# A change to a kernel

A Trainium2 kernel in raw Bass. Each change is traced through the code before it is run; then its result is given, and at the end why.

## The inputs

From the reference program:

~~~python
D_MODEL = 1024
BATCH = 1
SEQ = 512
DEPTH = 1
DEC_BATCH = 8
DEC_SEQ = 1
PAST_LEN = 1024
PAGE_SIZE = 128
N_META = 16
NORM_EPS = 1e-6
RW_HEAD = 64
RW_DIM = D_MODEL // 2
RW_HEADS = RW_DIM // RW_HEAD
W_LORA = 64
A_LORA = 64
G_LORA = 128
RW_PROJ = 3 * RW_DIM + W_LORA + A_LORA + G_LORA
RW_LN_EPS = 64e-5
DA_DK = 64
DA_DV = 2 * DA_DK
DA_DIM = D_MODEL // 2
DA_HEADS = DA_DIM // DA_DV
DA_QK = DA_HEADS * 2 * DA_DK
DA_V = DA_HEADS * DA_DV
Q_BLOCK = 128
IN_WIDTH = RW_PROJ + 2 * DA_QK + DA_V + 2 * D_MODEL
N_KEYS = 128
N_EXPERTS = N_KEYS * N_KEYS
PEER_HEADS = 8
PEER_TOPK = 16
PEER_DQ = 256
PEER_DHALF = PEER_DQ // 2
PEER_BLOCK = 256
kernel_name = "rwkv7_diffattn_peer_hybrid_step"
F32 = jnp.float32
~~~

The reference program's inputs, by name, type and shape:

~~~text
x_prompt: float32 [1, 512, 1024]
x_sample: float32 [8, 1, 1024]
cache_k: float32 [1, 80, 128, 4, 2, 64]
cache_v: float32 [1, 80, 128, 4, 128]
state_wkv: float32 [1, 8, 8, 64, 64]
state_shift: float32 [1, 8, 1792]
page_table: int32 [8, 8]
meta: float32 [16, 1024]
norm1_g: float32 [1, 1024]
w_in: float32 [1, 1024, 5376]
rw_mu: float32 [1, 1792]
rw_w0: float32 [1, 512]
rw_w2: float32 [1, 64, 512]
rw_a0: float32 [1, 512]
rw_a2: float32 [1, 64, 512]
rw_g2: float32 [1, 128, 512]
rw_kk: float32 [1, 512]
rw_ka: float32 [1, 512]
rw_rk: float32 [1, 8, 64]
rw_ln_g: float32 [1, 512]
rw_ln_b: float32 [1, 512]
w_rw_br: float32 [1, 512, 1024]
da_qn_g: float32 [1, 64]
da_kn_g: float32 [1, 64]
da_lam: float32 [1, 4, 64]
da_subln_g: float32 [1, 128]
w_da_br: float32 [1, 512, 1024]
w_out: float32 [1, 1024, 1024]
norm2_g: float32 [1, 1024]
peer_wq: float32 [1, 1024, 2048]
peer_subkeys: float32 [1, 2, 128, 128]
peer_u: float32 [1, 16384, 1024]
peer_v: float32 [1, 16384, 1024]
~~~

## The kernel

This version passes the check below. Parts that the changes do not touch are left out, as marked.

~~~python
import math
from contextlib import ExitStack
import concourse.bass as bass
from concourse import mybir
F32 = mybir.dt.float32
F32R = mybir.dt.float32r
U32 = mybir.dt.uint32
I32 = mybir.dt.int32
ALU = mybir.AluOpType
ACT = mybir.ActivationFunctionType
AX = mybir.AxisListType
P = 128
D = 1024
KD = D // P
META, SEQ, DEC = 16, 512, 8
NP_ = META + SEQ
T = NP_ + DEC
TQ = SEQ + DEC
TT = 5
SPARSE = 128
DT = TQ - SPARSE
# ... lines 22 to 31 left out
HA, DV = 4, 128
PAGE, NPAGE, PAST = 128, 8, 1024
HC = 2 * HA
PH, TOPK, KEYS = 8, 16, 128
# ... lines 36 to 49 left out
        self.nc, self.name, self.ctx, self.sems, self.place = nc, name, ExitStack(), [], {}
# ... lines 51 to 55 left out
        for sem in self.sems:
            self.nc.sync.sem_clear(sem)
    def sb(self, name, shape, dt=F32):
        self.place[name] = -(-self.nc.sbuf_base // 32) * 32
        return self.ctx.enter_context(self.nc.sbuf_tensor(f"{self.name}_{name}", shape, dt))
    def over(self, name, shape, dt, other, stage):
        return self.nc.alloc_sbuf_tensor_at(f"{self.name}_{name}", shape, dt, offset=stage.place[other])
    def ps(self, name, shape, dt=F32):
        return self.ctx.enter_context(self.nc.psum_tensor(f"{self.name}_{name}", shape, dt))
    def sem(self, name):
        self.sems.append(self.ctx.enter_context(self.nc.semaphore(f"{self.name}_{name}")))
        return self.sems[-1]
# ... lines 68 to 70 left out
    def __init__(self, eng, sem, i=None, per=0):
        self.eng, self.sem, self.n, self.i, self.per = eng, sem, 0, i, per
# ... lines 73 to 81 left out
def sc(nc):
    return nc.scalar.activation
# ... lines 84 to 90 left out
        rows = s.sb("rows", [P, P])
# ... lines 92 to 98 left out
        blk = s.block()
# ... lines 100 to 176 left out
        def _(act):
            act.wait_ge(dots, 2)
            sc(nc)(ls[:, :], ls[:, :], ACT.Exp).then_inc(exps, 1)
        @blk.tensor
        def _(pe):
            pe.wait_ge(params, 16 * nload)
            pe.wait_ge(made, 1)
            nc.tensor.transpose(pt[:, 0:NPAR], rows[0:NPAR, :], c["ident"][0:NPAR, 0:NPAR]).then_inc(turned, 1)
# ... lines 185 to 189 left out
        rows, turned, copied = s.sem("rows"), s.sem("turned"), s.sem("copied")
        blk = s.block()
        xp, xs, me = ins["x_prompt"][0], ins["x_sample"][:, 0, :], ins["meta"]
        @blk.sync
        def _(sp):
            sp.dma_start(xt[0:META, 0, :], me).then_inc(rows, 16)
            sp.dma_start(xt[META:P, 0, :], xp[0:P - META, :]).then_inc(rows, 16)
            sp.dma_start(xt[:, 1:4, :], xp[P - META:4 * P - META, :].rearrange("(j p) d -> p j d", p=P)).then_inc(rows, 16)
            sp.dma_start(xt[0:META, 4, :], xp[4 * P - META:SEQ, :]).then_inc(rows, 16)
            sp.dma_start(xt[META:META + DEC, 4, :], xs).then_inc(rows, 16)
        @blk.tensor
        def _(pe):
            pe.wait_ge(rows, 5 * 16)
            for n in range(2 * TT):
                j, half = n // 2, n % 2
                w = min(P, T - P * j)
                if n >= 4:
                    pe.wait_ge(copied, n - 3)
                for q in range(4):
                    last = nc.tensor.transpose(pt[n % 4][:, q, 0:w], xt[0:w, j, (4 * half + q) * P:(4 * half + q + 1) * P],
                                               c["ident"][0:w, 0:w])
                last.then_inc(turned, 1)
        @blk.vector
        def _(dve):
            for n in range(2 * TT):
                j, half = n // 2, n % 2
                w = min(P, T - P * j)
                dve.wait_ge(turned, n + 1)
                nc.vector.tensor_copy(xT[:, 4 * half:4 * half + 4, j * P:j * P + w], pt[n % 4][:, :, 0:w]).then_inc(copied, 1)
def channel_norm(nc, name, c, src, x0, n, gcol, dst, rs=None):
    h = n // 2
    with Stage(nc, name) as s:
# ... lines 222 to 225 left out
        blk = s.block()
        @blk.scalar
        def _(act):
            for k in range(KD):
                sc(nc)(sq[:, k, :], src[:, k, x0:x0 + n], ACT.Square).then_inc(squared, 1)
            act.wait_ge(summed, 1)
            sc(nc)(rs.rearrange("p (a b) -> p a b", a=2), ms[:, :, 0:h], ACT.Sqrt, bias=c["eps"][:, 0:1],
                   scale=1.0 / D).then_inc(rooted, 1)
        @blk.tensor
        def _(pe):
            for k in range(KD):
                pe.wait_ge(squared, k + 1)
                for a in range(2):
                    last = nc.tensor.matmul(ms[:, a, 0:h], c["ones"][:, :], sq[:, k, a * h:a * h + h],
                                            start=(k == 0), stop=(k == KD - 1))
            last.then_inc(summed, 1)
        @blk.vector
        def _(dve):
            dve.wait_ge(rooted, 1)
            nc.vector.reciprocal(rs, rs).then_inc(inv, 1)
            dve.wait_ge(inv, 1)
            for k in range(KD if dst is not None else 0):
                nc.vector.scalar_tensor_tensor(out=dst[:, k, :], in0=src[:, k, x0:x0 + n],
                                               scalar=c["par"][:, gcol + k:gcol + k + 1], in1=rs,
                                               op0=ALU.mult, op1=ALU.mult)
# ... lines 251 to 255 left out
def project_and_prepare(nc, ins, c, xT, xn, xh, xl, rs, proj, mix, rw, gscr, outs):
# ... lines 257 to 262 left out
    with Stage(nc, "front") as s:
# ... lines 264 to 267 left out
        at = 0
# ... lines 269 to 282 left out
        (normed, xhigh, xlow, highs, lows, done, out, prev, loras, shifted, step, low, kkp, bon) = (
            s.sem(n) for n in ("normed", "xhigh", "xlow", "highs", "lows", "done", "out", "prev", "loras", "shifted", "step", "low",
                               "kkp", "bon"))
        sht_made, sht_taken, lora, sig, kks, root, inv, kb, united, lasts, tok, bons, bonused, g_made, g_taken, stored = (
            s.sem(n) for n in ("sht_made", "sht_taken", "lora", "sig", "kks", "root", "inv", "kb", "united", "lasts", "tok", "bons", "bonused",
                               "g_made", "g_taken", "stored"))
        blk = s.block()
# ... lines 290 to 294 left out
        def _(sp):
# ... lines 296 to 300 left out
            def keep(g):
                sp.wait_ge(out, NR + g + 1)
                sp.dma_start(gscr[:, g, :], gst[g % 2][:, :]).then_inc(gstored[g % 2], 16)
# ... lines 304 to 529 left out
def rwkv_chunks(nc, c, proj, rw, yT, outs, scratch):
    NL = len(LEVELS)
    G = 3
    assert NCH % G == 0
    with Stage(nc, "chunk") as s:
        W = [P, RB, C]
# ... lines 536 to 541 left out
        eP, eN, eA, W0, U, S = (s.sb(n, W) for n in ("eP", "eN", "eA", "W0", "U", "S"))
        srow = W0
        at, bt, kt, rt, vc, AkT, RbT, RkT, XT, V, Bt, Kt = (
# ... lines 545 to 550 left out
        first = [0, 8, 0]
        low = [8, 12, 0]
        expd, prodb, turned, final, stored, group, stated = (
            s.sem(n) for n in ("expd", "prodb", "turned", "final", "stored", "group", "stated"))
        dsem, prod, asem = ([s.sem(f"{n}{k}") for k in range(G)] for n in ("dsem", "prod", "asem"))
        SCALED, MASKED_ = 5, 5 + 2 + (NL - 1) + 2 + 4
        D = MASKED_ + 3 * (NL - 1) - 1
        PR = 1 + 2 * (NL - 1)
        DB, PB = 7, 4
        blk = s.block()
# ... lines 561 to 591 left out
                    nc.tensor.matmul(out[0:32, 0, 0:1], c["ones"][:, 0:32], c["ones"][:, 0:1], start=True, stop=True)
# ... lines 593 to 696 left out
        def _(sp):
            sp.wait_ge(final, 1)
            for e in range(2):
                dst = outs["wkv_prompt"][0, 0].rearrange("(m e) v k -> e v m k", e=2)
                sp.dma_start(dst[e], srow[64 * e:64 * e + 64, :, :]).then_inc(stored, 16)
            sp.wait_ge(stored, 32)
def project_and_finish(nc, ins, c, xh, xl, proj, mix, rw, yT, yo, v_tok, outs, scr, rows_out):
# ... lines 704 to 710 left out
    with Stage(nc, "join") as s:
# ... lines 712 to 726 left out
        G = {"k": slice(0, 8), "q": slice(32, 40), "o": slice(64, 72)}
        acc = [s.ps(f"acc{b}", [P, 2, 512]) for b in range(2)]
        pm = s.ps("pm", [P, 4, 512])
        one, sums = pm[:, 0:2, :], pm[:, 2:4, :]
        loaded = [s.sem(f"loaded{b}") for b in range(2)]
        highs, lows, done, out = (s.sem(n) for n in ("highs", "lows", "done", "out"))
        step, dec, turned, rows, state, there, back, gath, again, yturn, ytaken, stored = (
# ... lines 734 to 737 left out
        blk = s.block()
# ... lines 739 to 744 left out
        def _(sp):
# ... lines 746 to 753 left out
            def store(prompt, sample, x, rest, sem):
                sp.dma_start(prompt[0:SEQ, :].rearrange("(j p) d -> p j d", p=P), x[:, 0:4, :]).then_inc(sem, 16)
                sp.dma_start(prompt[SEQ:NP_, :], rest[0:META, :]).then_inc(sem, 16)
                sp.dma_start(sample, rest[META:META + DEC, :]).then_inc(sem, 16)
# ... lines 758 to 790 left out
        def _(pe):
# ... lines 792 to 815 left out
            def scale(g, m, *free):
# ... lines 817 to 826 left out
                    last = nc.tensor.transpose(one[:, 0, m * DEC:(m + 1) * DEC], yr[:, m * P:(m + 1) * P], c["ident"][0:DEC, 0:DEC])
# ... lines 828 to 883 left out
                    last = nc.tensor.transpose(pm[0:DEC, q % 4, m * P:(m + 1) * P], vt[:, q, m, :], c["ident"][:, :])
# ... lines 885 to 899 left out
        def _(act):
# ... lines 901 to 915 left out
            def root(g):
# ... lines 917 to 920 left out
                bias, scale = {"k": (c["eps"][G[g], 0:1], 1.0 / 64), "q": (c["eps"][G[g], 2:3], 1.0),
# ... lines 922 to 955 left out
        def _(dve):
            chain = Chain(dve, step)
            W = [P, HV, N]
# ... lines 959 to 1050 left out
def attend_prompt(nc, ins, c, proj, v_tok, oT, past, rows_out):
    WM = NP_
    with Stage(nc, "att") as s:
        dist = s.sb("dist", [P, WM])
        S = [[s.sb(f"S{b}{e}", [P, WM]) for e in range(2)] for b in range(2)]
        A = s.sb("A", [P, WM])
# ... lines 1057 to 1061 left out
        built, scored, biased, expd, mixed, turned, copied, summed, taken, step = (
            s.sem(n) for n in ("built", "scored", "biased", "expd", "mixed", "turned", "copied", "summed", "taken", "step"))
        blk = s.block()
# ... lines 1065 to 1067 left out
        blocks = lambda i: [(j, P if j <= i else META) for j in range(i + 2)]
        @blk.sync
        def _(sp):
            sp.dma_start(past["pages"][:, :], ins["page_table"].rearrange("b n -> (b n)").unsqueeze(0)).then_inc(ptab, 16)
            sp.wait_ge(ptab, 16)
            for b in range(2):
                load_pages(sp, past["ck"], past["pages"], b * NPAGE, past["K"][b], fetched)
            sp.wait_ge(fetched, 16 * 2 * NPAGE)
            sp.wait_ge(rows_out, 16 * 4)
        @blk.gpsimd
        def _(pool):
            nc.gpsimd.iota(dist[:, :], pattern=[[-1, WM]], base=META + 3 * P, channel_multiplier=1,
                           allow_small_or_imprecise_dtypes=True).then_inc(built, 1)
            pool.wait_ge(built, 1)
            nc.gpsimd.affine_select(out=dist[:, :], in_=dist[:, :], compare_op=ALU.is_ge, fill=MASKED, base=META + 3 * P,
                                    pattern=[[-1, WM]], channel_multiplier=1).then_inc(built, 1)
# ... lines 1084 to 1104 left out
                    last = nc.tensor.transpose(pT[0:w, j, :], A[:, j * P:j * P + w], c["ident"][:, :])
# ... lines 1106 to 1162 left out
def attend_sample(nc, c, proj, oT, past, vnew):
    zs = PAD + NP_
    with Stage(nc, "dec") as s:
        K, V, vn, pages = (past[n] for n in ("K", "V", "vn", "pages"))
        Q = s.sb("Q", [P, DEC, 512])
        bias = s.sb("bias", [P, NPAGE, 2, HA])
        Sc = s.sb("Sc", [P, NPAGE, 2, HA])
        rows = s.sb("rows", [HC, PAST + 1])
# ... lines 1171 to 1175 left out
        at = s.sb("at", [P, NPAGE, HA])
# ... lines 1177 to 1189 left out
        blk = s.block()
# ... lines 1191 to 1198 left out
        def _(sp):
            for b in range(2):
                sp.sem_inc(kin[b], 16 * NPAGE)
            with sp.Fori(1, DEC // 2) as i:
                for b in range(2):
                    sp.wait_ge(kfree[b], i)
                    load_pages(sp, past["ck"], pages, i * (2 * NPAGE) + b * NPAGE, K[b], kin[b])
# ... lines 1206 to 1221 left out
        def _(pe):
# ... lines 1223 to 1229 left out
                    last = nc.tensor.matmul(pQ[b % 2][:, h * P:(h + 1) * P], q, c["ident"][:, :], start=True, stop=True)
# ... lines 1231 to 1233 left out
                last = nc.tensor.matmul(pN[0:HC, b:b + 1], qk[:, b, :, :].rearrange("p e h -> p (e h)"), c["ones"][:, 0:1],
                                        start=True, stop=True)
            last.then_inc(newd, 1)
            def turn(i, off):
                pe.wait_ge(sdone, i * 2 + (off + 1))
                for pg in range(NPAGE):
                    last = nc.tensor.transpose(pR[:, pg * P:(pg + 1) * P], Sc[:, pg, :, :].rearrange("p e h -> p (e h)"), c["ident"][:, :])
                last.then_inc(turned, 1)
# ... lines 1242 to 1270 left out
        def _(act):
# ... lines 1272 to 1287 left out
            def keep(i, off):
                b = off % 2
                act.wait_ge(summed, i * 2 + (off + 1))
                sc(nc)(orow[:, bass.ds(i * 2 + off, 1), :], pO[:, :].unsqueeze(1), ACT.Copy).then_inc(kept, 1)
                act.sem_inc(vfree[b], 1)
            def first(i, off):
# ... lines 1294 to 1305 left out
        def _(dve):
# ... lines 1307 to 1341 left out
            def scale(i, off, n):
# ... lines 1343 to 1346 left out
            def first(i, off):
# ... lines 1348 to 1365 left out
def merge_branches(nc, ins, c, mix, gates, gscr, xT, mixed):
# ... lines 1367 to 1371 left out
    A = [m if m < 2 else 2 * m for m in range(KD)]
    B = [m + 2 if m < 2 else 2 * m + 1 for m in range(KD)]
    O = [NT + j for j in range(KD)]
    with Stage(nc, "close") as s:
# ... lines 1376 to 1384 left out
        highs, lows, done, taken, gates_in = (s.sem(n) for n in ("highs", "lows", "done", "taken", "gates_in"))
# ... lines 1386 to 1389 left out
        blk = s.block()
        g = PCOL["da_subln_g"]
        @blk.sync
        def _(sp):
# ... lines 1394 to 1405 left out
            for h in range(2):
                for b in (0, KD):
                    rows = slice(b + 4 * h, b + 4 * h + 4)
# ... lines 1409 to 1440 left out
                    last = nc.tensor.matmul(nb[:, a, 0:H], c["ones"][:, :], sq[j % 2][:, a * H:a * H + H],
                                            start=(j == 0), stop=(j == KD - 1))
# ... lines 1443 to 1573 left out
def split_columns(nc, c, x, hi, lo, xs):
    with Stage(nc, "split") as s:
        pt = [s.ps(f"pt{b}", [P, 4, P]) for b in range(2)]
        cut, turned = s.sem("cut"), s.sem("turned")
        blk = s.block()
        @blk.tensor
        def _(pe):
            for b in range(2):
                for q in range(4):
                    last = nc.tensor.transpose(pt[b][:, q, :], x[:, 4 * b + q, DT:TQ], c["ident"][:, :])
                last.then_inc(turned, 1)
        @blk.scalar
        def _(act):
            for k in range(KD):
                sc(nc)(hi[:, k, :], x[:, k, 0:DT], ACT.Copy).then_inc(cut, 1)
            for b in range(2):
                act.wait_ge(turned, b + 1)
                sc(nc)(xs[:, b * 512:(b + 1) * 512], pt[b][:, :, :].rearrange("p q d -> p (q d)"), ACT.Copy)
        @blk.vector
        def _(dve):
# ... lines 1594 to 1604 stand in the diff
    wv = ins["peer_wq"][0].rearrange("(c p) n -> p c n", p=P)
    uv = ins["peer_u"][0].rearrange("(a b) d -> a b d", b=KEYS)
    with Stage(nc, "pick") as s:
        wt = [s.sb(f"w{b}", [P, KD, P]) for b in range(2)]
        kr = s.sb("kr", [P, 2, P])
        kT = s.sb("kT", [P, 2, P])
        qT = s.sb("qT", [P, 2, TQ])
        S = [s.sb(f"S{g}", [P, TT * 2, KEYS])[0:w] for g in range(2)]
        S2 = [s.sb(f"S2{b}", [P, KEYS])[0:w] for b in range(2)]
# ... lines 1614 to 1626 left out
        U = [s.sb(f"U{b}", [P, D]) for b in range(2)]
        UT = [s.sb(f"UT{b}", [P, KD, P]) for b in range(2)]
        hid = [s.sb(f"hid{b}", [P, DT]) for b in range(2)]
        acc = s.ps("acc", [P, 2, 512])
        pS = s.ps("pS", [P, 12, KEYS])
        pU = s.ps("pU", [P, 2, 4, P])
        pH = s.ps("pH", [P, 512])
        (keys, kturn, kcop, scored, copied, step, halved, paired, matched, looked, shifted, expd, chosen, turned, taken) = (
            s.sem(n) for n in ("keys", "kturn", "kcop", "scored", "copied", "step", "halved", "paired", "matched", "looked",
                               "shifted", "expd", "chosen", "turned", "taken"))
        loaded, done, u_in, kept = ([s.sem(f"{n}{e}") for e in range(2)] for n in ("loaded", "done", "u_in", "kept"))
# ... lines 1638 to 1643 stand in the diff
                if h:
                    sp.wait_ge(done[e], h)
                sp.dma_start(wt[e][:, :, :], wv[:, :, (2 * h + e) * P:(2 * h + e + 1) * P]).then_inc(loaded[e], 16)
            def table(n):
                if n >= 2:
                    sp.wait_ge(u_turned, 2 * (n - 1))
                sp.dma_start(U[n % 2][:, :], uv[:, n, :]).then_inc(u_in[n % 2], 16)
            def keep(n):
                sp.wait_ge(gelued, n + 1)
                sp.dma_start(hscr[:, n, :], hid[n % 2][:, :]).then_inc(kept[n % 2], 16)
            sp.dma_start(kr[:, :, :], ins["peer_subkeys"][0].rearrange("c k d -> k c d")).then_inc(keys, 16)
            table(0)
            for e in range(2):
# ... lines 1657 to 1675 stand in the diff
                pe.wait_ge(u_in[n % 2], 16 * (n // 2 + 1))
                for a in range(2):
                    if n:
                        pe.wait_ge(cut, 2 * n - 1 + a)
                    for k in range(4):
                        last = nc.tensor.transpose(pU[:, a, k, :], U[n % 2][:, (4 * a + k) * P:(4 * a + k + 1) * P], c["ident"][:, :])
                    last.then_inc(u_turned, 1)
            def hidden_of(n):
                pe.wait_ge(cut, 2 * n + 2)
                if n:
                    pe.wait_ge(gelued, n)
                for k in range(KD):
                    last = nc.tensor.matmul(pH[:, 0:DT], UT[n % 2][:, k, :], xn[:, k, 0:DT], start=(k == 0), stop=(k == KD - 1))
                last.then_inc(hidden, 1)
            def query(h, e):
# ... lines 1691 to 1697 left out
                last.then_inc(done[e], 1)
# ... lines 1699 to 1704 left out
                                                start=True, stop=True)
                last.then_inc(scored, 1)
            pe.wait_ge(keys, 16)
            for e in range(2):
                last = nc.tensor.transpose(pS[:, e, :], kr[:, e, :], c["ident"][:, :])
# ... lines 1710 to 1725 stand in the diff
                    last = nc.tensor.transpose(pS[:, q * NJ + j, 0:WD], ex[0:WD, j, q, :, :].rearrange("p h k -> p (h k)"),
                                               c["ident"][0:WD, 0:WD])
            last.then_inc(turned, 1)
        @blk.scalar
        def _(act):
            def cut_table(n):
                for a in range(2):
                    act.wait_ge(u_turned, 2 * n + a + 1)
                    if n >= 2:
                        act.wait_ge(hidden, n - 1)
                    sc(nc)(UT[n % 2][:, 4 * a:4 * a + 4, :], pU[:, a, :, :], ACT.Copy).then_inc(cut, 1)
            def gelu(n):
                act.wait_ge(hidden, n + 1)
                if n >= 2:
                    act.wait_ge(kept[n % 2], 16 * (n // 2))
                sc(nc)(hid[n % 2][:, :], pH[:, 0:DT], ACT.Gelu).then_inc(gelued, 1)
            def query(h, e):
                act.wait_ge(done[e], h + 1)
                if h:
                    act.wait_ge(scored, h)
                sc(nc)(halves3(qT[:, e:e + 1, :]), acc[:, :, 0:h2], ACT.Copy).then_inc(queried, 1)
            def score(h):
                act.wait_ge(scored, h + 1)
                act.wait_ge(halved, h + 1)
                sc(nc)(S[h % 2][:, :, :], pS[0:w, 0:2 * TT, :], ACT.Copy).then_inc(copied, 1)
            act.wait_ge(kturn, 1)
# ... lines 1752 to 1767 stand in the diff
            for q in range(3):
                sc(nc)(eT[:, q, :].rearrange("p (j t) -> p j t", j=NJ), pS[:, q * NJ:(q + 1) * NJ, 0:WD], ACT.Copy).then_inc(taken, 1)
        @blk.gpsimd
        def _(pool):
            def pairs(i, off):
                g = off % 2
                pool.wait_ge(halved, i * 2 + (off + 3))
                nc.gpsimd.tensor_tensor(cand[g][:, :, :, :], v[g][:, :, 0, :].unsqueeze(3).to_broadcast([w, TT, TOPK, TOPK]),
                                        v[g][:, :, 1, :].unsqueeze(2).to_broadcast([w, TT, TOPK, TOPK]), ALU.add).then_inc(paired, 1)
# ... lines 1777 to 1792 left out
        def _(dve):
            chain = Chain(dve, step)
            dve.sem_inc(halved, 2)
# ... lines 1796 to 1821 left out
            for h in range(PH):
# ... lines 1823 to 1836 left out
                iota = c["iota"][0:w, 0:TOPK].unsqueeze(1).to_broadcast([w, TT * TOPK, TOPK])
                for e in range(2):
                    pick = rf[:, e, :, :].rearrange("p j a -> p (j a)").unsqueeze(2).to_broadcast([w, TT * TOPK, TOPK])
                    nc.vector.tensor_tensor(one[e][:, :, :, :].rearrange("p j a b -> p (j a) b"), pick, iota,
                                            ALU.is_equal).then_inc(matched, 1)
            nc.vector.tensor_tensor(ex[:, :, 2, :, :], best[:, :, :, :], best[:, :, :, 0:1].to_broadcast([w, TT, PH, TOPK]),
                                    ALU.subtract).then_inc(shifted, 1)
            key_indices(PH - 1)
            dve.wait_ge(expd, 1)
            chain(nc.vector.tensor_reduce(z[:, :, :], ex[:, :, 2, :, :], AX.X, ALU.add))
            chain(nc.vector.reciprocal(z[:, :, :], z[:, :, :]))
            nc.vector.tensor_tensor(ex[:, :, 2, :, :], ex[:, :, 2, :, :], z[:, :, :].unsqueeze(3).to_broadcast([w, TT, PH, TOPK]),
                                    ALU.mult).then_inc(chosen, 1)
            flat = lambda q: ex[:, NJ, q, :, :].rearrange("p h k -> p (h k)")
            chain(nc.vector.scalar_tensor_tensor(out=idf[:, :], in0=flat(0), scalar=float(KEYS), in1=flat(1),
                                                 op0=ALU.mult, op1=ALU.add))
# ... lines 1853 to 1960 stand in the diff
    vv = ins["peer_v"][0].rearrange("(a b) d -> a b d", b=KEYS)
    with Stage(nc, "experts") as s:
        U = [s.sb(f"U{b}", [P, 2, D]) for b in range(2)]
        V = [s.sb(f"V{b}", [P, 2, D]) for b in range(2)]
        M = [s.sb(f"M{b}", [P, 2, DT]) for b in range(2)]
        UH = [s.sb(f"UH{e}", [P, KD, P], F32R) for e in range(2)]
        UL = [s.sb(f"UL{e}", [P, KD, P], F32R) for e in range(2)]
        VH = [s.sb(f"VH{b}", [P, 2, D], F32R) for b in range(2)]
        VL = [s.sb(f"VL{b}", [P, 2, D], F32R) for b in range(2)]
        G = [s.sb(f"G{e}", [P, DT]) for e in range(2)]
# ... lines 1971 to 1973 left out
        hid = s.sb("hid", [P, K])
        pU = [s.ps(f"pU{a}", [P, 4, P]) for a in range(2)]
        pH = [s.ps(f"pH{a}", [P, 512]) for a in range(2)]
        pV = [s.ps(f"pV{a}", [P, 512]) for a in range(4)]
        u_in, v_in, m_in = ([s.sem(f"{n}{b}") for b in range(2)] for n in ("u_in", "v_in", "m_in"))
        landed = [s.sem(f"landed{n}") for n in range(SLOTS)]
        turned, u_hi, u_lo, hidden, gelued, gated, g_hi, g_lo, v_hi, v_lo, summed, added = (
            s.sem(n) for n in ("turned", "u_hi", "u_lo", "hidden", "gelued", "gated", "g_hi", "g_lo", "v_hi", "v_lo",
                               "summed", "added"))
        spent, own = s.sem("spent"), s.sem("own")
        blk = s.block()
# ... lines 1985 to 1996 left out
        def schedule(eng, first, body, tail, between=None):
# ... lines 1998 to 2015 left out
        def load(sp, q):
            k = q.b
            at = bass.ds(q.count(2, 0), 2)
# ... lines 2019 to 2034 left out
        def _(sp):
            schedule(sp, lambda: (load(sp, Pair(0)), load(sp, Pair(1))), lambda p, q, r: load(sp, r), lambda: None)
        def turn(pe, q, st):
            e, a = st // 2, st % 2
            if st == 0:
                pe.wait_ge(u_in[q.b], q.loads())
            if q.after(NE + 1) or st >= 2:
                pe.wait_ge(u_lo, q.ucount(4, st - 1))
            for k in range(4):
                last = nc.tensor.transpose(pU[a][:, k, :], U[q.b][:, e, (4 * a + k) * P:(4 * a + k + 1) * P], c["ident"][:, :])
            last.then_inc(turned, 1)
# ... lines 2046 to 2090 left out
        def gelu(act, q, e):
            act.wait_ge(hidden, q.ucount(2, e + 1))
            if q.after(1):
                act.wait_ge(g_lo, q.count(2, e - 1))
            sc(nc)(G[e][:, :], pH[e][:, 0:DT], ACT.Gelu).then_inc(gelued, 1)
# ... lines 2096 to 2101 left out
        def _(act):
# ... lines 2103 to 2109 left out
            def first():
# ... lines 2111 to 2120 left out
            def between():
                act.wait_ge(spent, K)
                sc(nc)(hid[:, :], hid[:, :], ACT.Gelu).then_inc(own, 1)
# ... lines 2124 to 2133 left out
        def gather(pool, n):
            table = ins["peer_u"] if n < K else ins["peer_v"]
            if n >= SLOTS:
                pool.wait_ge(spent, n - SLOTS + 1)
            nc.gpsimd.indirect_dma_start(row[n % SLOTS], None, table[0],
                                         bass.IndirectOffsetOnAxis(ap=rows_of[:, n % K:n % K + 1], axis=0)).then_inc(landed[n % SLOTS], 16)
        @blk.gpsimd
        def _(pool):
            def all_of(q):
# ... lines 2143 to 2151 stand in the diff
                    gather(pool, n)
            all_of(Pair(NQ - 1))
        def rest_u(dve, q, st):
            e, a = st // 2, st % 2
            dve.wait_ge(u_hi, q.ucount(4, st + 1))
            nc.vector.tensor_tensor(UL[e][:, 4 * a:4 * a + 4, :], pU[a][:, :, :], UH[e][:, 4 * a:4 * a + 4, :].bitcast(F32),
                                    ALU.subtract).then_inc(u_lo, 1)
        def gate(dve, q, e):
            dve.wait_ge(m_in[q.b], q.loads(2))
            if early(q):
                dve.wait_ge(u_in[q.b], q.loads())
# ... lines 2163 to 2165 left out
            else:
                dve.wait_ge(gelued, q.ucount(2, e + 1))
                made = G[e][:, :]
            nc.vector.tensor_tensor(G[e][:, :], made, M[q.b][:, e, :], ALU.mult).then_inc(gated, 1)
        def add(dve, q, n):
            dve.wait_ge(summed, q.count(ND, n + 1))
            nc.vector.tensor_tensor(acc[:, n, 0:DT], pV[n % 4][:, 0:DT], acc[:, n, 0:DT], ALU.add).then_inc(added, 1)
        def use_row(dve, n):
            dve.wait_ge(landed[n % SLOTS], 16 * (n // SLOTS + 1))
            if n < K:
                nc.vector.scalar_tensor_tensor(out=row[n % SLOTS], in0=row[n % SLOTS], scalar=1.0, in1=xs[:, :],
                                               op0=ALU.mult, op1=ALU.mult, accum_out=hid[:, n:n + 1]).then_inc(spent, 1)
            else:
                if n == K:
                    dve.wait_ge(own, 1)
                    nc.vector.tensor_tensor(hid[:, :], hid[:, :], gate_of[:, :], ALU.mult).then_inc(own, 1)
# ... lines 2182 to 2184 left out
                nc.vector.scalar_tensor_tensor(out=ys[:, :], in0=row[n % SLOTS], scalar=hid[:, n - K:n - K + 1], in1=ys[:, :],
                                               op0=ALU.mult, op1=ALU.add).then_inc(spent, 1)
# ... lines 2187 to 2208 left out
STORED = [(j * WD, WD) for j in range(NJ)] + [(DT, SPARSE)]
def store_rows(nc, c, acc, ys, outs):
    with Stage(nc, "store") as s:
        rows = [s.sb(f"rows{b}", [P, D]) for b in range(2)]
        pt = [s.ps(f"pt{b}", [P, 4, P]) for b in range(4)]
        turned, copied, stored = s.sem("turned"), s.sem("copied"), [s.sem(f"stored{b}") for b in range(2)]
        blk = s.block()
        @blk.tensor
        def _(pe):
            for n in range(2 * TT):
                j, half = n // 2, n % 2
                t0, w = STORED[j]
                if n >= 4:
                    pe.wait_ge(copied, n - 3)
                for q in range(4):
                    last = nc.tensor.transpose(pt[n % 4][0:w, q, :], acc[:, 4 * half + q, t0:t0 + w], c["ident"][:, :])
                last.then_inc(turned, 1)
        @blk.vector
        def _(dve):
            for n in range(2 * TT):
                j, half = n // 2, n % 2
                t0, w = STORED[j]
# ... lines 2231 to 2240 left out
        def _(sp):
            for j, (t0, w) in enumerate(STORED):
                sp.wait_ge(copied, 2 * j + 2)
                prompt = min(w, SEQ - t0)
                sp.dma_start(outs["y_prompt"][0, t0:t0 + prompt, :], rows[j % 2][0:prompt, :]).then_inc(stored[j % 2], 16)
            sp.dma_start(outs["y_sample"][:, 0, :], rows[NJ % 2][SPARSE - DEC:SPARSE, :]).then_inc(stored[NJ % 2], 16)
            sp.wait_ge(stored[0], 64)
            sp.wait_ge(stored[1], 32)
def hybrid_step(nc, ins, outs, scr):
    with ExitStack() as whole:
# ... lines 2251 to 2257 left out
        xn = g.sb("xn", [P, KD, T])
        mixed = xn[:, :, 0:TQ]
        acc = xT[:, :, META:T]
        with ExitStack() as inner:
# ... lines 2262 to 2265 left out
            with ExitStack() as mixers:
# ... lines 2267 to 2273 left out
                with ExitStack() as rwkv:
# ... lines 2275 to 2282 left out
                    project_and_finish(nc, ins, c, xh, xl, proj, mix, rw, yT, yo, v_tok, outs, scr, rows_out)
# ... lines 2284 to 2286 left out
                        "pages": m.sb("pages", [1, DEC * NPAGE], I32),
                        "ck": ins["cache_k"][0].rearrange("n p h c d -> n p (h c d)"),
                        "cv": ins["cache_v"][0].rearrange("n p h v -> n p (h v)")}
                attend_prompt(nc, ins, c, proj, v_tok, oT, past, rows_out)
                attend_sample(nc, c, proj, oT, past, scr["v"])
# ... lines 2292 to 2305 stand in the diff
            xh = b.sb("xh", [P, KD, DT], F32R)
            xl = b.sb("xl", [P, KD, DT], F32R)
            xs = b.sb("xs", [P, D])
            split_columns(nc, c, mixed, xh, xl, xs)
            flat = xn[:, :, :].rearrange("p k t -> p (k t)")
            peer_experts(nc, ins, c, xh, xl, scr["gates"], mlast, acc, xs, ys, rows_of, gate_of,
                         [flat[:, n * D:(n + 1) * D] for n in range(4)], hscr)
# ... lines 2313 to 2322 left out
def kernel(**inputs):
# ... lines 2324 to 2328 left out
    arrays, ins, outs, scr = {}, {}, {}, {}
    for name in _INS:
        a = _np.ascontiguousarray(inputs[name])
        arrays[f"in_{name}"] = a
        ins[name] = nc.dram_tensor(f"in_{name}", a.shape, _mybir.dt.from_np(a.dtype), kind="ExternalInput").ap()
    for name, shape in _OUTS.items():
        outs[name] = nc.dram_tensor(f"out_{name}", shape, F32, kind="ExternalOutput").ap()
    for name, shape in _SCRATCH.items():
        scr[name] = nc.dram_tensor(f"scratch_{name}", shape, F32, kind="Internal").ap()
# ... lines 2338 to 2340 left out
~~~

## The check

Each version is built for the chip and then run in the instruction-level simulator with its race detector on. The run must end, and the outputs must be finite and agree with the reference within bounds. A version can fail by a data race, a semaphore race, a deadlock, NaN or inf, wrong values, a read of memory that it has not written, or a refusal by the build. The simulator fills memory that was never written with NaN and refuses most reads of bytes that still belong to an earlier tile.

## Change 1, to the kernel above

~~~diff
--- before.py
+++ after.py
@@ -1594,11 +1594,13 @@
             for k in range(KD):
                 dve.wait_ge(cut, k + 1)
                 nc.vector.tensor_tensor(lo[:, k, :], x[:, k, 0:DT], hi[:, k, :].bitcast(F32), ALU.subtract)
-SPREAD = [(0, P + DEC), (P + DEC, P), (2 * P + DEC, 96), (360, 32)]
+WITH_HEAD = [0, 0, 0, 1, 1, 1, 1, 20]
+PICK_BLOCKS = sum(WITH_HEAD)
+SPREAD_BLOCKS, STORE_BLOCKS = 12, 4
+EARLY = PICK_BLOCKS + SPREAD_BLOCKS + STORE_BLOCKS
+SPREAD = [(0, 120), (120, 120), (240, 120), (360, 32)]
 TAIL = SPREAD[-1][1]
-TS = 2
-TB = 8
-EARLY = 3
+TB = 4
 def peer_choose(nc, ins, c, xn, eT, rows_of, gate_of, hscr):
     w = P
     h2 = TQ // 2
@@ -1638,6 +1640,9 @@
         queried, u_turned, cut, hidden, gelued = (s.sem(n) for n in ("queried", "u_turned", "cut", "hidden", "gelued"))
         blk = s.block()
         NEG = -3.0e38
+        def blocks(h):
+            first = sum(WITH_HEAD[:h])
+            return range(first, first + WITH_HEAD[h])
         @blk.sync
         def _(sp):
             def weights(h, e):
@@ -1657,19 +1662,15 @@
                 weights(0, e)
             table(1)
             for h in range(PH):
-                n = EARLY * h
-                table(n + 2)
                 if h + 1 < PH:
                     weights(h + 1, 0)
-                    table(n + 3)
-                keep(n)
-                if h + 1 < PH:
                     weights(h + 1, 1)
-                    table(n + 4)
-                keep(n + 1)
-                keep(n + 2)
+                for n in blocks(h):
+                    if n + 2 < PICK_BLOCKS:
+                        table(n + 2)
+                    keep(n)
             for b in range(2):
-                sp.wait_ge(kept[b], 16 * (EARLY * PH // 2))
+                sp.wait_ge(kept[b], 16 * (PICK_BLOCKS // 2))
         @blk.tensor
         def _(pe):
             def turn(n):
@@ -1710,16 +1711,15 @@
             last.then_inc(kturn, 1)
             pe.wait_ge(kcop, 1)
             for h in range(PH):
-                n = EARLY * h
-                turn(n)
                 query(h, 0)
-                hidden_of(n)
-                turn(n + 1)
                 query(h, 1)
-                hidden_of(n + 1)
-                turn(n + 2)
                 score(h)
-                hidden_of(n + 2)
+                for n in blocks(h):
+                    if n == 0:
+                        turn(0)
+                    if n + 1 < PICK_BLOCKS:
+                        turn(n + 1)
+                    hidden_of(n)
             pe.wait_ge(chosen, 1)
             for q in range(3):
                 for j in range(NJ):
@@ -1752,16 +1752,15 @@
             sc(nc)(kT[:, :, :], pS[:, 0:2, :], ACT.Copy).then_inc(kcop, 1)
             act.sem_inc(copied, 1)
             for h in range(PH):
-                n = EARLY * h
-                cut_table(n)
                 query(h, 0)
-                gelu(n)
-                cut_table(n + 1)
                 query(h, 1)
-                gelu(n + 1)
-                cut_table(n + 2)
                 score(h)
-                gelu(n + 2)
+                for n in blocks(h):
+                    if n == 0:
+                        cut_table(0)
+                    if n + 1 < PICK_BLOCKS:
+                        cut_table(n + 1)
+                    gelu(n)
             act.wait_ge(shifted, 1)
             sc(nc)(ex[:, :, 2, :, :], ex[:, :, 2, :, :], ACT.Exp).then_inc(expd, 1)
             act.wait_ge(turned, 1)
@@ -1853,108 +1852,151 @@
             nc.vector.tensor_copy(rows_of[:, :], idf[:, :])
             dve.wait_ge(chosen, 1)
             nc.vector.tensor_copy(gate_of[:, :], flat(2))
-def peer_spread(nc, c, eT, mscr, mlast):
-    NG = TB // TS
+def peer_spread(nc, ins, c, xn, eT, mscr, mlast, hscr):
+    NG = 4
+    NU = DT // TB
+    RING = 3
+    NB = SPREAD_BLOCKS + STORE_BLOCKS
+    STEPS = NU // SPREAD_BLOCKS
+    uv = ins["peer_u"][0].rearrange("(a b) d -> a b d", b=KEYS)
     with Stage(nc, "spread") as s:
-        M = [s.sb(f"M{b}", [P, KEYS, P + DEC]) for b in range(2)]
+        M = [s.sb(f"M{b}", [P, KEYS, SPREAD[b][1]]) for b in range(2)]
         end = M[1][:, :, :].rearrange("p e t -> p (e t)")[:, 0:KEYS * TAIL].rearrange("p (e t) -> p e t", t=TAIL)
         place = [M[0], M[1], M[0], end]
-        et = s.sb("et", [P, 3, TB])
-        e1 = s.sb("e1", [P, 1, TB])
-        e1used = s.sb("e1used", [P, NG])
-        A = [s.sb(f"A{g}", [P, TS, KEYS]) for g in range(NG)]
-        B = [s.sb(f"B{g}", [P, TS, KEYS]) for g in range(NG)]
-        pm = [s.ps(f"pm{g}", [P, 4, KEYS])[:, 0:TS, :] for g in range(NG)]
-        far = s.sb("far", [P, TS, KEYS])
-        estep, e1step, hot, first_hot, ready, farstep, near = (
-            s.sem(n) for n in ("estep", "e1step", "hot", "first_hot", "ready", "farstep", "near"))
-        done, out = ([s.sem(f"{n}{g}") for g in range(NG)] for n in ("done", "out"))
-        stored = [s.sem(f"stored{b}") for b in range(2)]
+        A = [s.sb(f"A{g}", [P, TB, KEYS]) for g in range(RING)]
+        B = [s.sb(f"B{g}", [P, TB, KEYS]) for g in range(RING)]
+        U = [s.sb(f"U{b}", [P, D]) for b in range(2)]
+        UT = [s.sb(f"UT{b}", [P, KD, P]) for b in range(2)]
+        hid = [s.sb(f"hid{b}", [P, DT]) for b in range(2)]
+        pm = [s.ps(f"pm{g}", [P, 4, KEYS])[:, 0:2, :] for g in range(NG)]
+        pU = s.ps("pU", [P, 2, 4, P])
+        pH = [s.ps(f"pH{b}", [P, 512]) for b in range(2)]
+        first, second, done, out = (s.sem(n) for n in ("first", "second", "done", "out"))
+        u_turned, cut, hidden, gelued = (s.sem(n) for n in ("u_turned", "cut", "hidden", "gelued"))
+        u_in, kept, stored = ([s.sem(f"{n}{b}") for b in range(2)] for n in ("u_in", "kept", "stored"))
         blk = s.block()
+        last_of = {(t0 + w) // TB - 1: n for n, (t0, w) in enumerate(SPREAD)}
         @blk.sync
         def _(sp):
-            for n, (t0, w) in enumerate(SPREAD):
-                sp.wait_ge(ready, n + 1)
+            def table(n):
+                if n >= 2:
+                    sp.wait_ge(u_turned, 2 * (n - 1))
+                sp.dma_start(U[n % 2][:, :], uv[:, PICK_BLOCKS + n, :]).then_inc(u_in[n % 2], 16)
+            def keep(n):
+                sp.wait_ge(gelued, n + 1)
+                sp.dma_start(hscr[:, PICK_BLOCKS + n, :], hid[n % 2][:, :]).then_inc(kept[n % 2], 16)
+            def store(n):
+                t0, w = SPREAD[n]
+                sp.wait_ge(out, 2 * ((t0 + w) // TB))
                 where = mscr[:, :, t0:t0 + w] if n + 1 < len(SPREAD) else mlast
                 sp.dma_start(where, place[n][:, :, 0:w]).then_inc(stored[n % 2], 16)
+            table(0)
+            table(1)
+            for u in range(NU):
+                n, k = divmod(u, STEPS)
+                if k == STEPS - 1 and n < SPREAD_BLOCKS:
+                    if n + 2 < NB:
+                        table(n + 2)
+                    keep(n)
+                if u in last_of:
+                    store(last_of[u])
+            for n in range(SPREAD_BLOCKS, NB):
+                if n + 2 < NB:
+                    table(n + 2)
+                keep(n)
             for b in range(2):
                 sp.wait_ge(stored[b], 16 * len(SPREAD[b::2]))
+                sp.wait_ge(kept[b], 16 * (NB // 2))
         @blk.tensor
         def _(pe):
-            for g in range(NG):
-                pe.sem_inc(done[g], 1)
-            with pe.Fori(0, DT // TB) as i:
-                for g in range(NG):
-                    pe.wait_ge(hot, i * NG + (g + 2))
-                    if g == 0:
-                        pe.wait_ge(near, i + 1)
-                    if g % 2:
-                        pe.wait_ge(first_hot, i * (NG // 2) + (g // 2 + 2))
-                    pe.wait_ge(out[g], i + 1)
-                    for t in range(TS):
-                        last = nc.tensor.matmul(pm[g][:, t, :], A[g][:, t, :], B[g][:, t, :], start=True, stop=True)
-                    last.then_inc(done[g], 1)
+            def turn(n):
+                pe.wait_ge(u_in[n % 2], 16 * (n // 2 + 1))
+                for a in range(2):
+                    if n:
+                        pe.wait_ge(cut, 2 * n - 1 + a)
+                    for k in range(4):
+                        last = nc.tensor.transpose(pU[:, a, k, :], U[n % 2][:, (4 * a + k) * P:(4 * a + k + 1) * P], c["ident"][:, :])
+                    last.then_inc(u_turned, 1)
+            def hidden_of(n, rows):
+                if rows.start == 0:
+                    pe.wait_ge(cut, 2 * n + 2)
+                    if n >= 2:
+                        pe.wait_ge(gelued, n - 1)
+                for k in rows:
+                    last = nc.tensor.matmul(pH[n % 2][:, 0:DT], UT[n % 2][:, k, :], xn[:, k, 0:DT], start=(k == 0), stop=(k == KD - 1))
+                if rows.stop == KD:
+                    last.then_inc(hidden, 1)
+            turn(0)
+            for u in range(NU):
+                pe.wait_ge(second, u + 1)
+                for g in range(2):
+                    v = 2 * u + g
+                    if v >= NG:
+                        pe.wait_ge(out, v - NG + 1)
+                    for t in range(2):
+                        last = nc.tensor.matmul(pm[v % NG][:, t, :], A[u % RING][:, 2 * g + t, :], B[u % RING][:, 2 * g + t, :],
+                                                start=True, stop=True)
+                    last.then_inc(done, 1)
+                n, k = divmod(u, STEPS)
+                if n < SPREAD_BLOCKS:
+                    hidden_of(n, range(k * KD // STEPS, (k + 1) * KD // STEPS))
+                    if k == STEPS // 2:
+                        turn(n + 1)
+            for n in range(SPREAD_BLOCKS, NB):
+                if n + 1 < NB:
+                    turn(n + 1)
+                hidden_of(n, range(KD))
         @blk.scalar
         def _(act):
-            for g in range(NG):
-                act.sem_inc(out[g], 1)
-            keys1 = eT[:, :, :].rearrange("p q t -> p (q t)")
-            def first_matrices(i):
-                for t in range(TS):
-                    sc(nc)(far[:, t, :], c["iota"][:, :], ACT.Abs, bias=keys1[:, bass.ds(i * TB + t, 1)], scale=-1.0).then_inc(farstep, 1)
-                act.wait_ge(farstep, i * TS + TS)
-                sc(nc)(A[0][:, :, :], far[:, :, :], ACT.Relu, bias=c["ones"][:, 0:1], scale=-1.0).then_inc(near, 1)
-            first_matrices(0)
-            for n, (t0, w) in enumerate(SPREAD):
+            def cut_table(n):
+                for a in range(2):
+                    act.wait_ge(u_turned, 2 * n + a + 1)
+                    if n >= 2:
+                        act.wait_ge(hidden, n - 1)
+                    sc(nc)(UT[n % 2][:, 4 * a:4 * a + 4, :], pU[:, a, :, :], ACT.Copy).then_inc(cut, 1)
+            def gelu(n):
+                act.wait_ge(hidden, n + 1)
                 if n >= 2:
+                    act.wait_ge(kept[n % 2], 16 * (n // 2))
+                sc(nc)(hid[n % 2][:, :], pH[n % 2][:, 0:DT], ACT.Gelu).then_inc(gelued, 1)
+            cut_table(0)
+            for u in range(NU):
+                n = next(i for i, (t0, w) in enumerate(SPREAD) if u * TB < t0 + w)
+                t0 = SPREAD[n][0]
+                if n >= 2 and u * TB == t0:
                     act.wait_ge(stored[n % 2], 16 * (n // 2))
-                with act.Fori(t0 // TB, (t0 + w) // TB) as i:
-                    act.wait_ge(near, i + 1)
-                    act.wait_ge(done[0], i + 2)
-                    first_matrices(i + 1)
-                    for g in range(NG):
-                        act.wait_ge(done[g], i + 2)
-                        at = bass.ds(i * TB + (g * TS - t0), TS)
-                        sc(nc)(place[n][:, :, at].rearrange("p e t -> p t e"), pm[g][:, :, :], ACT.Copy).then_inc(out[g], 1)
-                for g in range(NG):
-                    act.wait_ge(out[g], (t0 + w) // TB + 1)
-                act.sem_inc(ready, 1)
-        @blk.gpsimd
-        def _(pool):
-            pool.sem_inc(first_hot, 1)
-            with pool.Fori(0, DT // TB) as i:
-                pool.wait_ge(first_hot, i * (NG // 2) + 1)
-                nc.gpsimd.tensor_copy(e1[:, :, :], eT[:, 0:1, bass.ds(i * TB, TB)]).then_inc(e1step, 1)
-                for g in range(1, NG, 2):
-                    if g == 1:
-                        pool.wait_ge(e1step, i + 1)
-                    pool.wait_ge(done[g], i + 1)
-                    nc.gpsimd.tensor_tensor(e1used[:, g:g + 1], c["iota"][:, 0:1], c["iota"][:, 0:1], ALU.add)
-                    for t in range(TS):
-                        q = g * TS + t
-                        last = nc.gpsimd.tensor_scalar(A[g][:, t, :], c["iota"][:, :], e1[:, 0, q:q + 1], None, ALU.is_equal)
-                    last.then_inc(first_hot, 1)
+                for g in range(2):
+                    v = 2 * u + g
+                    act.wait_ge(done, v + 1)
+                    at = u * TB + 2 * g - t0
+                    sc(nc)(place[n][:, :, at:at + 2].rearrange("p e t -> p t e"), pm[v % NG][:, :, :], ACT.Copy).then_inc(out, 1)
+                n, k = divmod(u, STEPS)
+                if k == STEPS // 2 and n < SPREAD_BLOCKS:
+                    cut_table(n + 1)
+                if k == 0 and 0 < n <= SPREAD_BLOCKS:
+                    gelu(n - 1)
+            for n in range(SPREAD_BLOCKS, NB):
+                if n + 1 < NB:
+                    cut_table(n + 1)
+                gelu(n)
         @blk.vector
         def _(dve):
-            dve.sem_inc(hot, 1)
-            with dve.Fori(0, DT // TB) as i:
-                dve.wait_ge(hot, i * NG + 1)
-                nc.vector.tensor_copy(et[:, :, :], eT[:, :, bass.ds(i * TB, TB)]).then_inc(estep, 1)
-                dve.wait_ge(estep, i + 1)
-                for g in range(NG):
-                    dve.wait_ge(done[g], i + 1)
-                    for t in range(TS):
-                        q = g * TS + t
-                        if g % 2 == 0 and g > 0:
-                            nc.vector.tensor_scalar(A[g][:, t, :], c["iota"][:, :], et[:, 0, q:q + 1], None, ALU.is_equal)
-                        last = nc.vector.tensor_scalar(B[g][:, t, :], c["iota"][:, :], et[:, 1, q:q + 1], et[:, 2, q:q + 1],
-                                                       ALU.is_equal, ALU.mult)
-                    last.then_inc(hot, 1)
+            iota = c["iota"][:, :].unsqueeze(1).to_broadcast([P, TB, KEYS])
+            for u in range(NU):
+                if u >= RING:
+                    dve.wait_ge(done, 2 * (u - RING) + 2)
+                e1 = eT[:, 0, u * TB:(u + 1) * TB].unsqueeze(2).to_broadcast([P, TB, KEYS])
+                nc.vector.tensor_tensor(A[u % RING][:, :, :], e1, iota, ALU.is_equal).then_inc(first, 1)
+                for t in range(TB):
+                    q = u * TB + t
+                    last = nc.vector.tensor_scalar(B[u % RING][:, t, :], c["iota"][:, :], eT[:, 1, q:q + 1], eT[:, 2, q:q + 1],
+                                                   ALU.is_equal, ALU.mult)
+                last.then_inc(second, 1)
 def peer_experts(nc, ins, c, xh, xl, mscr, mlast, acc, xs, ys, rows_of, gate_of, spare, hscr):
     NQ = KEYS // 2
     NB = NQ - 2
     ND = KD
-    NE = EARLY * PH // 2
+    NE = EARLY // 2
     TURN = 36
     K = PH * TOPK
     uv = ins["peer_u"][0].rearrange("(a b) d -> a b d", b=KEYS)
@@ -2143,9 +2185,9 @@
                 rest_v(pool, q)
                 rest_g(pool, q, 0)
                 rest_g(pool, q, 1)
+            all_of(Pair(0))
             for n in range(SLOTS):
                 gather(pool, n)
-            all_of(Pair(0))
             for m in range(NB):
                 all_of(Pair(m + 1))
                 for n in range(until(m) + SLOTS, min(2 * K, until(m + 1) + SLOTS)):
@@ -2292,14 +2334,14 @@
             gates = b.sb("gates", [P, 2 * KD, TQ])
             merge_branches(nc, ins, c, mix, gates, gscr, xT, mixed)
         mlast = nc.dram_tensor("scratch_last", (KEYS, KEYS, TAIL), F32, kind="Internal").ap()
-        hscr = nc.dram_tensor("scratch_hidden", (KEYS, EARLY * PH, DT), F32, kind="Internal").ap()
+        hscr = nc.dram_tensor("scratch_hidden", (KEYS, EARLY, DT), F32, kind="Internal").ap()
         rows_of = g.sb("rows_of", [P, PH * TOPK], U32)
         gate_of = g.sb("gate_of", [P, PH * TOPK])
         with ExitStack() as inner:
             b = open_in(inner)
             eT = b.sb("eT", [P, 3, DT])
             peer_choose(nc, ins, c, mixed, eT, rows_of, gate_of, hscr)
-            peer_spread(nc, c, eT, scr["gates"], mlast)
+            peer_spread(nc, ins, c, mixed, eT, scr["gates"], mlast, hscr)
         ys = g.sb("ys", [P, D])
         with ExitStack() as inner:
             b = open_in(inner)
~~~

### Trace

1. The hunks, in order.
 - Constants: WITH_HEAD = [0,0,0,1,1,1,1,20], so PICK_BLOCKS = 24. SPREAD_BLOCKS = 12, STORE_BLOCKS = 4, EARLY = 40 (a block count now, not blocks per head). SPREAD widths become 120, 120, 120, 32; TAIL stays 32; TB = 4; TS is removed.
 - peer_choose: `blocks(h)`; the sync, tensor and scalar loops regroup `table`, `keep`, `turn`, `hidden_of`, `cut_table` and `gelu` after `score(h)`.
 - peer_spread: rewritten, with static loops, a ring of 3 A/B tiles, 4 pm banks, and pU, pH, U, UT and hid for sixteen more blocks. The Pool part and the dynamic loops are removed.
 - peer_experts: NE = EARLY // 2 = 20 (12 before); `all_of(Pair(0))` moves before the first gathers.
 - hybrid_step: hscr is (128, 40, 392); peer_spread gets ins, mixed and hscr.

2. Shapes. DT = 520 - 128 = 392, NU = 98, STEPS = 98 // 12 = 8. The SPREAD ends 120, 240, 360, 392 are multiples of 4, so no unit crosses a part. `last_of` = {29:0, 59:1, 89:2, 97:3}. M[1] holds 128*120 = 15360 elements and `end` takes 4096. All fit.

3. Does the regrouped pick deadlock? Nothing happens for h = 0..2 except weights, queries and scores. At h = 3 the tensor engine does turn(0), turn(1), hidden_of(0). turn(1) waits cut 1 and 2, which cut_table(0) gives; the scalar engine reaches it after score(3). hidden_of(0) waits cut 2. Scalar then does cut_table(1) and gelu(0), on hidden 1. Sync has issued both weights(4, e) on done[e] >= 4, which the queries of head 3 give, and then `table(2)` needs u_turned 2 and `keep(0)` gelued 1. Head 4's queries need weights already issued. No cycle appears.

4. Middle and last trips of pick. At n = 10, turn(11) waits cut 21 and 22, cut_table(10). cut_table(11) waits hidden 10, so hidden_of(9), the last reader of UT[1], is over. hidden_of(10) waits gelued 10, freeing the single pH. At n = 23 turn and table are skipped; kept[b] ends at 16*12, matching `16 * (PICK_BLOCKS // 2)`. U[n % 2] reload `table(n + 2)` waits u_turned 2(n+1), turn n complete. Closed. Lines of `query` and `score` on the tensor engine are partly left out, but their order relative to each other is unchanged.

5. Space in spread. PSUM: four pm banks, two for pU, two for pH: eight of eight. SBUF: M 122880, A 6144, B 6144, U 8192, UT 8192, hid 3136, total 154688 bytes, against about 148600 before. Growth is about 6 KiB. With xn and xT (17152 each), eT 4704, rows_of and gate_of 1024, the sum is near 194.7 KB before constants, under roughly 208 KiB. The constants are left out, so the total is not exact.

6. Do the one-hot tiles reach the matmul finished? DVE writes A with `.then_inc(first, 1)`, which nothing waits on, then four `tensor_scalar` into B, the last incrementing `second`. The tensor engine waits only `second >= u + 1`. The PSUM page of the Trainium skill states that VectorE queues are strict FIFO and that an engine-attached update fires on completion. A therefore completes before the last B. B's inputs are iota and eT, not A, so no same-engine read-after-write exists. `first` is merely idle.

7. Ring reuse. At u = 3 DVE waits done >= 2, both matmul groups of u = 0; at u = 97, done >= 190, unit 94. Matches RING = 3. Operands: A is `is_equal` of eT broadcast along keys with iota broadcast along t, both SBUF from partition 0; B takes two fp32 [P, 1] pointers. eT is written over 3 x 392 columns by the twelve pick copies (NJ * WD = 392) before that stage ends.

8. pm banks. For v >= 4 the tensor engine waits out >= v - 3, i.e. copy v - 4 done; scalar waits done >= v + 1. Two start=True matmuls in one bank accumulate nothing between them. Closed.

9. Interleaved hidden matmuls. For u < 96, rows = range(k, k+1), one of eight per unit. Other matmuls go to other banks, and the PSUM page says a first_mm clears only the bank that it writes, so the open group in pH keeps its bits. At k = 0 it waits cut 2n+2; cut_table(n) ran at scalar unit 8(n-1)+4. For n >= 2 it waits gelued n-1, that is gelu(n-2), at scalar unit 8(n-1). At k = 4 turn(n+1) waits cut 2n+1+a, already given. At u = 92, turn(12) runs.

10. Does scalar block tensor? At u = 8n scalar first copies both groups and then runs gelu(n-1), needing hidden n, issued at unit 8n-1. At u = 8n+4 cut_table(n+1) needs turn(n+1), which the tensor engine issues after unit 8n+4's spread matmuls; those need only out of unit 8n+2. At u = 96 gelu(11) runs. In the tail n = 12: turn(13), hidden_of(12); cut_table(13), gelu(12). gelu(12) waits kept[0] >= 96: keeps 0,2,4,6,8,10. Closed, without a cycle.

11. Sync order. At u = 7: table(2), keep(0), whose gelu comes at scalar unit 8, independent of later sync work. store(0) comes after keep(2), waits out 60. Scalar at u = 60 waits stored[0] >= 16; store(0) precedes keep(3), so it is issued. At u = 90 it waits stored[1] >= 16; store(1) follows keep(6), gelued at scalar unit 56. table(13) is issued at u = 95, after keep(10) from scalar unit 88, in time for turn(13). table(14) follows store(3), out 196, which the loops give without table(14). Final counts: stored 32 each, kept 128 each. Each next DMA on a semaphore follows a wait on the prior one through turned, gelued or out.

12. Data. Spread blocks write hscr[:, 24..39], reading uv[:, 24..39]; pick wrote 0..23. Forty blocks are twenty pairs, NE = 20. mscr gets columns 0..359 and mlast 32, the same split at 360.

13. Pool reorder. Does all_of(Pair(0)) wait on rows? Printed Pool work waits on v and g products; DVE could block it only by using a row before gating pair 0. DVE's opening order is left out; the printed loop gathers later rows only after all_of(Pair(m + 1)), consistent with rows coming after pair work. The early/schedule bodies for NE = 20 are also left out; 20 stays even and below TURN.

14. Weighing: no printed line leaves an access unordered. The riskiest new access is the reuse of UT by `cut_table(n + 1)` amid split accumulation, closed by `act.wait_ge(hidden, n - 1)`. The remaining doubt lies in the unseen schedule with NE = 20 and the space total. The forecast is that it runs to the end with right values.

Verdict before the run: it passes the check (chance of passing: 80 in 100).

### Result

The version passed the check. It also gave the right result on a Trainium2 chip.

## Why change 1 passed

A near version failed with a semaphore race:

~~~text
SemaphoreRace: SP (I-11371) clears semaphore 124:pick_kept0 from 192 to 0 but is not ordered after these increments of it, which may then land after it:
  SP (I-8695) (incremented it to 192)
~~~

From that version to this one:

~~~diff
--- before.py
+++ after.py
@@ -1595,5 +1595,5 @@
                 dve.wait_ge(cut, k + 1)
                 nc.vector.tensor_tensor(lo[:, k, :], x[:, k, 0:DT], hi[:, k, :].bitcast(F32), ALU.subtract)
-WITH_HEAD = [0, 0, 0, 1, 1, 1, 1, 19]
+WITH_HEAD = [0, 0, 0, 1, 1, 1, 1, 20]
 PICK_BLOCKS = sum(WITH_HEAD)
 SPREAD_BLOCKS, STORE_BLOCKS = 12, 4
~~~

The change could most easily have broken at the end of the pick stage, where `self.nc.sync.sem_clear(sem)` resets the semaphores on SP. A clear must be ordered after every earlier increment of its semaphore; the message states that rule.

Each `keep(n)` is an SP `dma_start` that adds 16 to `kept[n % 2]`. The only SP wait on those semaphores in the printed tail is `sp.wait_ge(kept[b], 16 * (PICK_BLOCKS // 2))`, whose integer division covers both parities only when the block count is even. With `WITH_HEAD` summing to 24, blocks 0 to 23 give twelve keeps per parity: both semaphores end at 192 and the wait asks for 192, so every store has landed before the clear.

The near version ended `WITH_HEAD` in 19, so the sum was 23. Even blocks 0 to 22 still numbered twelve, taking `pick_kept0` to 192, while the wait asked for 16 * 11 = 176. The message names that gap: SP clears `pick_kept0` from 192, unordered after the increment to 192. Odd blocks numbered eleven, 176, which the wait did cover. The edited value 20 is the only differing line.

In `peer_spread`, `NB` is 16, so `16 * (NB // 2)` = 128 covers eight keeps per parity.

The trace in hindsight. The forecast was right. Step 4 decided it: "kept[b] ends at 16*12, matching" the wait, which is 192 on both sides; the near version lacked exactly that match. Step 14 nevertheless named the `UT` reuse as the riskiest access and did not mark the parity of `PICK_BLOCKS`.

Step 7 is false in "twelve pick copies": `for q in range(3)` issues three copies into `eT`; each takes NJ slots of `pS`.

Step 5 could not add the constants, and step 13 rested on left-out schedule lines for `NE` = 20 and on DVE's opening order. The pass settles the space total and shows that the moved `all_of(Pair(0))` does not deadlock in the simulator; the separate chip run gave the right result.

To carry over. When a change sets how many DMAs alternate over two semaphores, count each parity's increments against the final wait before the clear; a wait of the form `16 * (N // 2)` covers both parities only for even N.
